# A change to a kernel

A Trainium2 kernel in raw Bass. Each change is traced through the code before it is run; then its result is given, and at the end why.

## The inputs

From the reference program:

~~~python
D_MODEL = 1024
BATCH = 1
SEQ = 512
DEPTH = 1
GLA_HEADS = 4
GLA_DK = 128
GLA_DV = 256
GLA_GATE_RANK = 16
GLA_GATE_NORM = 16.0
GLA_CHUNK = 64
SWA_HEADS = 16
SWA_KV_HEADS = 4
SWA_HEAD_DIM = 64
SWA_WINDOW = 128
SWA_BLOCK = 128
ROPE_THETA = 500000.0
ROPE_DIM = SWA_HEAD_DIM // 4
PEER_HEADS = 8
PEER_NKEYS = 128
PEER_EXPERTS = PEER_NKEYS * PEER_NKEYS
PEER_QDIM = 256
PEER_TOPK = 16
PEER_TOKEN_BLOCK = 128
NORM_EPS = 1e-6
GLA_KW = GLA_HEADS * GLA_DK
GLA_VW = GLA_HEADS * GLA_DV
SWA_QW = SWA_HEADS * SWA_HEAD_DIM
SWA_KVW = SWA_KV_HEADS * SWA_HEAD_DIM
IN_SPLITS = (GLA_KW, GLA_KW, GLA_VW, GLA_VW, GLA_GATE_RANK, SWA_QW, SWA_KVW, SWA_KVW, D_MODEL, D_MODEL)
IN_WIDTH = sum(IN_SPLITS)
IN_SPLIT_POINTS = tuple(int(v) for v in np.cumsum(IN_SPLITS)[:-1])
N_HEADS_A = 8
HEAD_DIM_A = 64
ROPE_DIM_A = HEAD_DIM_A // 4
NOPE_DIM_A = HEAD_DIM_A - ROPE_DIM_A
KV_RANK = 128
IDX_HEADS = 8
IDX_DIM = 32
IDX_ROPE_DIM = IDX_DIM // 4
TOPK_MAX = 256
N_HEADS_B = 8
def setup_inputs(seed=0):
    out = dict(first_inputs(seed))
    for name, value in second_inputs(seed + 1).items():
        if name != "x":
            out[name + "_2"] = value
    return out
def setup_inputs(seed=0):
    import zlib
    import numpy as np
    out = dict(_drawn_inputs(seed))
    spreads = {}
    factors = {'norm_mix_g': 3.385,
     'b_gk': 3.519,
     'gla_norm_g': 6.246,
     'q_norm_g': 8.0,
     'k_norm_g': 8.0,
     'attn_sinks': 64.0,
     'norm_ffn_g': 8.0,
     'w_peer_q': 3.375,
     'peer_sub_keys': 3.372,
     'peer_u': 3.667,
     'peer_v': 3.343,
     'g_mix_2': 3.458,
     'g_kv_2': 28.946,
     'g_out_a_2': 64.0,
     'g_out_b_2': 64.0,
     'g_ffn_2': 37.198}
    for name, (base, spread) in spreads.items():
        noise = np.random.default_rng([zlib.crc32(name.encode()), seed]).standard_normal(out[name].shape)
        drawn = base * np.exp(spread * noise) if base else spread * noise
        out[name] = jnp.asarray(drawn.astype(out[name].dtype))
    for name, factor in factors.items():
        out[name] = (out[name] * factor).astype(out[name].dtype)
    return out
~~~

## The kernel

This version passes the check below. Parts that the changes do not touch are left out, as marked.

~~~python
from contextlib import ExitStack
import numpy as np
import concourse.bass as bass
from concourse import mybir
F32 = mybir.dt.float32
F32R = mybir.dt.float32r
I32 = mybir.dt.int32
U32 = mybir.dt.uint32
ALU = mybir.AluOpType
ACT = mybir.ActivationFunctionType
AX = mybir.AxisListType
T, D = 512, 1024
NB = T // 128
NC = D // 128
# ... lines 15 to 20 left out
R = 2
UNIT = 2048
def const_table():
    p = np.arange(128)
    cols, at = [], {}
    def add(name, a):
        a = np.asarray(a, np.float32).reshape(128, -1)
        at[name] = (sum(c.shape[1] for c in cols), a.shape[1])
        cols.append(a)
# ... lines 30 to 49 left out
    add("one", np.ones((128, 1)))
    return np.concatenate(cols, 1), at
class Tok:
    def __init__(self, sem=None, value=None):
        self.sem, self.value, self.used = sem, value, False
class Queue:
    def __init__(self, sem):
        self.sem, self.items, self.last, self.pending = sem, [], None, []
    def __call__(self, emit, *waits, chain=True):
        waits = [w for w in flat(waits) if w is not None]
        if chain and self.last is not None:
            waits.append(self.last)
# ... lines 62 to 65 left out
        tok = Tok(self.sem)
        self.items.append((emit, waits, tok))
        self.last = tok
        return tok
    def number(self):
        n = 0
        for _, _, tok in self.items:
            if tok.sem is self.sem and tok.used:
                n += 1
                tok.value = n
    def play(self, eng):
        seen = {}
        for emit, waits, tok in self.items:
            need = {}
            for w in waits:
                k = id(w.sem)
                if w.value > need.get(k, (None, 0))[1]:
                    need[k] = (w.sem, w.value)
# ... lines 84 to 88 left out
            if tok.sem is not self.sem:
                ins.then_inc(tok.sem, 16)
            elif tok.used:
                ins.then_inc(self.sem, 1)
# ... lines 93 to 98 left out
def build(nc, inp, out, at, gbuf, hbuf, mod_d, dbg=None):
    with ExitStack() as ctx:
        def sem(name):
            return ctx.enter_context(nc.semaphore(name))
        ncst = sum(n for _, n in at.values())
        cst = ctx.enter_context(nc.sbuf_tensor("cst", [128, ncst], F32))
        Xt = ctx.enter_context(nc.sbuf_tensor("xres", [128, NB * D], F32))
        Hh = ctx.enter_context(nc.sbuf_tensor("ht_hi", [128, NC * T], F32R))
# ... lines 107 to 113 stand in the diff
        PSt = ctx.enter_context(nc.psum_tensor("ps", [128, 8 * 512], F32))
        P = Queue(sem("s_pe"))
        A = Queue(sem("s_act"))
        V = Queue(sem("s_dve"))
        G = Queue(sem("s_pool"))
        S = Queue(sem("s_sp"))
        engines = [P, A, V, G]
        def c(name):
# ... lines 122 to 124 left out
        HTh = Hh[:, :].rearrange("p (c t) -> p c t", c=NC)
        HTl = Hl[:, :].rearrange("p (c t) -> p c t", c=NC)
        ident = c("ident")
        one = c("one")
        dma_count = {}
        def dma(s, dst, src, *waits):
            dma_count[id(s)] = dma_count.get(id(s), 0) + 16
            tok = Tok(s, dma_count[id(s)])
            waits = [w for w in flat(waits) if w is not None]
            for w in waits:
                w.used = True
            S.items.append((lambda e: e.dma_start(dst, src), waits, tok))
            return tok
        def barrier(*more):
            toks = [e.last for e in engines if e.last is not None] + [m for m in flat(more)]
            for e in engines:
                e.pending = e.pending + toks
            return toks
        def at_(o, n):
            assert o + n <= SCR
            return scr[:, o:o + n]
        def parts_at(o, n):
            assert o + n <= SCR
# ... lines 148 to 154 stand in the diff
            bank_free[b] = []
            return b, PSt[:, b * 512:(b + 1) * 512], free
        slot_sem = [sem(f"s_slot{i}") for i in range(R)]
        slot_free = [[] for _ in range(R)]
        slot_open = [True] * R
        part_free = [[] for _ in range(2)]
# ... lines 161 to 166 stand in the diff
            for k in range(count):
                planned(NC * n, wcols(w, a + n * k, n), raw=raw)
        def load(m):
            i = m % R
            view = ring[:, i * UNIT:(i + 1) * UNIT]
            toks = [dma(slot_sem[i], dst(view), src, slot_free[i] if k == 0 else [])
                    for k, (dst, src) in enumerate(plan[m][1])]
            slot_open[i] = False
            loaded.append((i, view, toks))
        def split(m):
            n, _, raw = plan[m]
            i, view, tl = loaded[m]
            if raw:
                ready.append((i, view, tl))
                return
            k = part_n[0] % 2
            part_n[0] += 1
# ... lines 184 to 194 stand in the diff
                going = False
                if len(loaded) < len(plan) and slot_open[len(loaded) % R]:
                    load(len(loaded))
                    going = True
# ... lines 199 to 205 stand in the diff
        def release(i, t):
            slot_free[i], slot_open[i] = [t], True
            pump()
        def take_cols(n=256):
            k, (hi, lo), t = take()
            return k, (cview(hi, n), cview(lo, n)), t
        def evac_parts(hi, lo, src, *waits):
            t1 = A(lambda e: e.activation(hi, src, ACT.Copy), *waits, chain=False)
            t2 = V(lambda e: e.tensor_tensor(lo, src, hi.bitcast(F32), ALU.subtract), *waits, t1, chain=False)
            return [t1, t2]
        def wcols(w, a, n, o=0, width=None):
            wd = width or n
            return (lambda v: v[:, 0:NC * wd].rearrange("p (c n) -> p c n", c=NC)[:, :, o:o + n],
                    w.rearrange("(c p) n -> p c n", p=128)[:, :, a:a + n])
        s_x = [sem(f"s_x{b}") for b in range(NB)]
        def load_x(*waits):
            return [dma(s_x[b], X[:, b, :], inp["x"][0, b * 128:(b + 1) * 128, :], waits) for b in range(NB)]
        t_x = load_x()
        s_cst = sem("s_cst")
        t_cst = dma(s_cst, cst[:, :], inp["cst"])
        small_n = [0]
        def small(dst, src, *waits):
            small_n[0] += 1
            return dma(sem(f"s_small{small_n[0]}"), dst, src, *waits)
# ... lines 230 to 233 left out
        def evac(dst, src, *waits):
            evac_i[0] += 1
            if evac_i[0] % 2:
                return A(lambda e: e.activation(dst, src, ACT.Copy), *waits, chain=False)
# ... lines 238 to 242 left out
        def transposes(src, dst, n, *waits, parted=False):
            toks = []
            for j0 in range(0, n, 4):
                k = min(4, n - j0)
                b, ps, free = bank()
# ... lines 248 to 251 left out
                pv = ps[:, 0:k * 128].rearrange("p (k t) -> p k t", k=k)
                t = evac_parts(*dst(j0, k), pv, t) if parted else [evac(dst(j0, k), pv, t)]
                bank_free[b] = t
                toks += t
            return toks
        def matmuls(ps, pairs, *waits):
            n = len(pairs)
            for i, (l, r) in enumerate(pairs):
                t = P(lambda e, i=i, l=l, r=r: e.matmul(ps, l, r, start=(i == 0), stop=(i == n - 1)),
                      waits if i == 0 else [], chain=False)
            return t
        def norm_T(gain, shift, o, rows, t_gain, meanwhile=None):
# ... lines 264 to 269 left out
            if meanwhile is not None:
                meanwhile()
            tl = [None, None]
            done = []
            def parted(b, turned):
                for j0, k, ps, t in turned:
                    bank_free[k] = evac_parts(HTh[:, j0:j0 + 4, b * 128:(b + 1) * 128],
                                              HTl[:, j0:j0 + 4, b * 128:(b + 1) * 128],
# ... lines 278 to 280 left out
            for b in range(NB):
                h = hb[b % 2]
                t = V(lambda e, b=b, h=h: e.scalar_tensor_tensor(
                    out=h, in0=X[:, b, :], scalar=ss[:, b:b + 1], in1=gain, op0=ALU.mult, op1=ALU.mult),
                    t_gain, t_r, tl[b % 2], chain=False)
                if shift is not None:
                    t = V(lambda e, h=h: e.tensor_tensor(h, h, shift, ALU.add), t)
                turned = []
                for j0 in (0, 4):
                    k, ps, free = bank()
                    for j in range(4):
                        t2 = P(lambda e, j=j, j0=j0, ps=ps, h=h: e.transpose(
                            ps[:, j * 128:(j + 1) * 128], h[:, (j0 + j) * 128:(j0 + j + 1) * 128], ident),
                            t, free if j == 0 else [], chain=False)
                    turned.append((j0, k, ps, t2))
                tl[b % 2] = t2
                if before is not None:
# ... lines 298 to 301 left out
        def three(lh, ll, rh, rl):
            return [(lh, rh), (lh, rl), (ll, rh)]
        def cols_major(wv, n0, th, tw):
            b, ps, free = bank()
            t = matmuls(ps, [x for cc in range(NC) for x in three(
                wv[0][:, cc, n0:n0 + 128], wv[1][:, cc, n0:n0 + 128], HTh[:, cc, :], HTl[:, cc, :])], th, tw, free)
            return b, ps, t
        def rows_major(wv, n, blk, th, tw):
            b, ps, free = bank()
            tk = slice(blk * 128, (blk + 1) * 128)
            t = matmuls(ps[:, 0:n], [x for cc in range(NC) for x in three(
                HTh[:, cc, tk], HTl[:, cc, tk], wv[0][:, cc, 0:n], wv[1][:, cc, 0:n])], th, tw, free)
            return b, ps, t
        def cview(v, n):
            return v[:, 0:NC * n].rearrange("p (c n) -> p c n", c=NC)
        def bc(ap, shape):
            return ap.broadcast_to(shape)
        def softmax_T(SS, H, L, PT, mrow, nrow, den, sink, es, logits, pt_free, fill):
            t_e, done = [], []
            def weights(g):
                hs = slice(4 * g, 4 * g + 4)
                t = V(lambda e: e.tensor_reduce(mrow[:, hs], SS[:, hs, :], AX.X, ALU.max), logits(g))
                if sink is not None:
                    t = V(lambda e: e.tensor_tensor(mrow[:, hs], mrow[:, hs], sink[:, hs], ALU.max))
                    V(lambda e: e.tensor_tensor(es[:, hs], sink[:, hs], mrow[:, hs], ALU.subtract))
                t = V(lambda e: e.tensor_scalar(nrow[:, hs], mrow[:, hs], -1.0, None, ALU.mult))
                for h in range(4 * g, 4 * g + 4):
                    t2 = A(lambda e, h=h: e.activation(SS[:, h, :], SS[:, h, :], ACT.Exp, bias=nrow[:, h:h + 1],
                                                       accum_out=den[:, h:h + 1]), t, chain=False)
                if sink is not None:
                    t2 = A(lambda e: e.activation(es[:, hs], es[:, hs], ACT.Exp), t)
                t_e.append(t2)
            def divided(g):
                hs = slice(4 * g, 4 * g + 4)
                if sink is not None:
                    V(lambda e: e.tensor_tensor(den[:, hs], den[:, hs], es[:, hs], ALU.add), t_e[g])
                V(lambda e: e.reciprocal(den[:, hs], den[:, hs]), t_e[g])
                return V(lambda e: e.tensor_tensor(SS[:, hs, :], SS[:, hs, :],
                                                   bc(den[:, hs].unsqueeze(2), [128, 4, L]), ALU.mult))
            def turned(g, t):
                for kt in range(L // 128):
                    b, ps, free = bank()
                    for j in range(4):
                        t2 = P(lambda e, j=j, kt=kt, ps=ps: e.transpose(
                            ps[:, j * 128:(j + 1) * 128], SS[:, 4 * g + j, kt * 128:(kt + 1) * 128], ident), t,
                            free if j == 0 else [], chain=False)
                    bank_free[b] = [A(lambda e, kt=kt, ps=ps: e.activation(
                        PT[:, kt, 4 * g:4 * g + 4, :], ps.rearrange("p (k t) -> p k t", k=4), ACT.Copy), t2, pt_free,
# ... lines 350 to 369 left out
        def log_sigmoid(z, t1, dst, *waits):
            t = A(lambda e: e.activation(t1, z, ACT.Abs), waits)
# ... lines 372 to 376 left out
        def dump(name, ap, *waits):
            if dbg is not None and name in dbg:
                shp = [s for s in ap.shape]
                o = nc.dram_tensor("dbg_" + name, shp, F32, kind="ExternalOutput").ap()
                s = sem("s_dbg_" + name)
                finish.append(dma(s, o, ap, [e.last for e in engines], waits))
# ... lines 383 to 399 left out
        wa, wb = [inp[f"w_branch_{k}"].rearrange("o a b -> (o a) b") for k in "ab"]
# ... lines 401 to 418 left out
        t_g = bcast(at_(0, D), row("norm_mix_g"))
        def gla():
            gain = at_(0, D)
            th = norm_T(gain, None, D, t_x, t_g, meanwhile=pump)
            bar = barrier()
# ... lines 424 to 440 left out
            i, v, tw = take_cols(128)
# ... lines 442 to 446 left out
            for dst in (QT, KT):
                for s in range(2):
                    i, v, tw = take_cols()
# ... lines 450 to 463 left out
            for s in range(4):
                i, v, tw = take_cols()
# ... lines 466 to 500 left out
            for s in range(4):
                i, v, tw = take_cols()
# ... lines 503 to 528 left out
            for blk in range(NB):
# ... lines 530 to 534 left out
                for half in range(2):
                    lo = half * 64
# ... lines 537 to 567 left out
            OAT = at_(OAT_O, 4096).rearrange("p (c t) -> p c t", c=NC)
# ... lines 569 to 574 left out
        th, OAT, bar, turn_a = gla()
        def sliding(w1, th, OAT, bar):
# ... lines 577 to 588 left out
            MA = X.rearrange("p b d -> p (b d)").rearrange("p (c t) -> p c t", c=NC)
            def branch_a():
                sg_free = [None] * 2
                for s in range(4):
                    i, v, tw = take_cols()
                    t_s = []
                    for j in range(2):
                        b, ps, t = cols_major(v, j * 128, th, tw)
                        t = A(lambda e, ps=ps, j=j: e.activation(SG[:, j, :], ps, ACT.Sigmoid), t, sg_free[j], chain=False)
                        bank_free[b] = [t]
                        t_s.append(t)
                        if j == 1:
                            part_free[i] = [P.last]
                        yield
                    i, v, tw = take()
                    w = cview(v, 256)
                    for j in range(2):
                        b, ps, free = bank()
                        t = matmuls(ps, [(w[:, cc, j * 128:(j + 1) * 128], OAT[:, cc, :]) for cc in range(NC)], tw, free)
# ... lines 608 to 614 left out
            def fill():
                next(rest, None)
            OBT = at_(OBT_O, 4096).rearrange("p (c t) -> p c t", c=NC)
            t_gq = [bcast(gq, row("q_norm_g"), bar), bcast(gk, row("k_norm_g"), bar), bcast(snk, row("attn_sinks"), bar)]
            cs = c("cos1").rearrange("p (b j) -> p b j", b=NB).unsqueeze(2)
            sn = c("sin1").rearrange("p (b j) -> p b j", b=NB).unsqueeze(2)
            def tidy(rows, ss, gain):
# ... lines 622 to 626 left out
                V(lambda e: e.tensor_tensor(hd, hd, bc(ss.unsqueeze(3), [128, 4, 4, 64]), ALU.mult), t_gq)
                V(lambda e: e.tensor_tensor(sq.rearrange("p (b h d) -> p b h d", b=NB, h=4), hd,
                                            bc(sq2(gain), [128, 4, 4, 64]), ALU.mult))
                tmp = [TM[:, 1024 + 128 * i:1152 + 128 * i].rearrange("p (b h j) -> p b h j", b=NB, h=4) for i in range(4)]
                sh = sq.rearrange("p (b h d) -> p b h d", b=NB, h=4)
                rope(sh[:, :, :, 0:8], sh[:, :, :, 8:16], bc(cs, [128, 4, 4, 8]), bc(sn, [128, 4, 4, 8]), tmp)
                return V(lambda e: e.tensor_copy(rows, sq.rearrange("p (b n) -> p b n", b=NB)))
            def sq2(gain):
                return gain.unsqueeze(1).unsqueeze(1)
# ... lines 636 to 643 left out
            for s in range(6):
                i, v, tw = take_cols()
                tp = []
                for blk in range(NB):
                    b, ps, t = rows_major(v, 256, blk, th, tw)
                    dst = SQb[:, blk, s * 256:(s + 1) * 256] if s < 4 else SK[:, blk, (s - 4) * 256:(s - 3) * 256]
                    t = evac(dst, ps[:, 0:256], t, bar)
                    bank_free[b] = [t]
                    tp.append(t)
                part_free[i] = [P.last]
# ... lines 654 to 670 left out
            for n in range(NB):
# ... lines 672 to 675 left out
                def logits(g, n=n, L=L, SSv=SSv, k0=k0, before=before):
                    h0 = 4 * g
                    for par in range(2):
                        b, ps, free = bank()
# ... lines 680 to 684 left out
                        t = V(lambda e, ps=ps, h0=h0, par=par, L=L, SSv=SSv: e.scalar_tensor_tensor(
                            out=SSv[:, h0 + par:h0 + par + 3:2, :], in0=ps[:, 0:2 * L].rearrange("p (m k) -> p m k", m=2),
                            scalar=0.125, in1=bc(band[:, 256 - L:256].unsqueeze(1), [128, 2, L]),
# ... lines 688 to 691 left out
                for g in range(4):
                    b, ps, free = bank()
# ... lines 694 to 708 left out
            t_gain = bcast(at_(12288, D), row("norm_ffn_g"), [e.last for e in engines])
            return OBT, MA, t_gain
        OBT, MA, t_gain = sliding(w1, th, OAT, bar)
        def join(w1, th, MA, OBT):
            GT = at_(0, 4096).rearrange("p (c t) -> p c t", c=NC)
            MT = at_(4096, 4096).rearrange("p (c t) -> p c t", c=NC)
            t_gate = [None] * NC
            for s in range(4):
                i, v, tw = take_cols()
                for j in range(2):
                    n = 2 * s + j
                    b, ps, t = cols_major(v, j * 128, th, tw)
                    t_gate[n] = A(lambda e, ps=ps, n=n: e.activation(GT[:, n, :], ps, ACT.Sigmoid), t, chain=False)
                    bank_free[b] = [t_gate[n]]
                part_free[i] = [P.last]
            for s in range(4):
                i, v, tw = take()
                w = cview(v, 256)
                for j in range(2):
                    n = 2 * s + j
                    b, ps, free = bank()
                    t = matmuls(ps, [(w[:, cc, j * 128:(j + 1) * 128], OBT[:, cc, :]) for cc in range(NC)], tw, free)
# ... lines 731 to 737 left out
            for s in range(4):
                i, v, tw = take()
                w = cview(v, 256)
                for blk in range(NB):
                    b, ps, free = bank()
                    t = matmuls(ps[:, 0:256], [(MT[:, cc, blk * 128:(blk + 1) * 128], w[:, cc, :]) for cc in range(NC)],
                                t_m, tw, free)
                    xv = X[:, blk, s * 256:(s + 1) * 256]
                    t = V(lambda e, xv=xv, ps=ps: e.tensor_tensor(xv, xv, ps[:, 0:256], ALU.add), t, t_x[blk], chain=False)
                    bank_free[b] = [t]
                    rows[blk] = [t, t_m]
# ... lines 749 to 797 stand in the diff
        def modulated(part, o, o_tmp, g_name, *waits):
            mod = at_(o, 2 * D)
            gb = at_(o_tmp, D)
            t_b = bcast(mod, mod_d[3072 * part:3072 * part + 2 * D], waits)
            t_g = bcast(gb, row(g_name), waits)
            gs = mod[:, D:2 * D]
            t = V(lambda e: e.scalar_tensor_tensor(out=gs, in0=gs, scalar=1.0, in1=gb, op0=ALU.add, op1=ALU.mult),
                  t_g, t_b)
            return mod[:, 0:D], gs, t
        s_gs, s_hs, s_hl = [[sem(f"s_{n}{i}") for i in range(2)] for n in ("gs", "hs", "hl")]
        s_gl = [sem(f"s_gl{i}") for i in range(3)]
        NU = 64
        def peer(gain, shift, gate_row, rows, t_gain, keys, nq, aside, later):
            th = norm_T(gain, shift, 0 if nq == 16 else 5112, rows, t_gain)
            bar = barrier()
# ... lines 813 to 815 left out
            for s in range(nq // 2):
                i, v, tw = take_cols()
                for j in range(2):
                    b, ps, t = cols_major(v, j * 128, th, tw)
                    t = evac(QP[:, :, 2 * s + j, :], ps.rearrange("p (b t) -> p b t", b=NB), t)
                    bank_free[b] = [t]
                    t_qp.append(t)
                part_free[i] = [P.last]
# ... lines 824 to 835 left out
            HL = [at_(o + 1024 + 128 * r, 128) for r in range(2)]
            HF = [at_(o + 1280 + 128 * r, 128) for r in range(2)]
            IX = [at_(o + 1536 + 128 * r, 128) for r in range(2)]
            GA = at_(o + 1792, 128).rearrange("p (h k) -> p h k", h=8)
            sm = at_(o + 1920, 8)
            o += 2048
            RT = at_(o, 1024).rearrange("p (r t) -> p r t", r=2)
            RG = parts_at(o + 1024, 1024).rearrange("p (r t) -> p r t", r=2)
# ... lines 844 to 851 stand in the diff
            t_h, t_g, t_w = {}, {}, {}
# ... lines 853 to 873 stand in the diff
                    b, ps, free = bank()
                    n = 4 if nq == 16 else 2
                    for m in range(n):
                        j = q * n + m
                        wd = 512 // n
                        t = matmuls(ps[:, m * wd:(m + 1) * wd],
                                    [(QP[:, tb, j, :], kv(j))], t_qp, tk, free if m == 0 else [])
                    t = A(lambda e, q=q, ps=ps: e.activation(SCS[tb][:, q * 512:(q + 1) * 512], ps, ACT.Copy), t,
                          chain=False)
                    bank_free[b] = [t]
                    toks.append(t)
                if tb == NB - 1 and ik is not None:
                    release(ik, P.last)
                return toks
            def top16(n, src, work, vals, idx, cost, *waits):
# ... lines 889 to 894 left out
                for g in range(n):
                    V(lambda e, g=g: e.match_replace(work[:, g, :], vals[:, g, 0:8], src[:, g, :], GONE), chain=False)
                yield cost
                for g in range(n):
                    V(lambda e, g=g: e.max(vals[:, g, 8:16], work[:, g, :]), chain=(g == 0))
                yield cost
                for g in range(n):
                    V(lambda e, g=g: e.max_index(idx[:, g, 8:16], vals[:, g, 8:16], work[:, g, :]), chain=(g == 0))
                yield cost
            t_rt = []
            def choose():
                t_sc = [scores(tb) for tb in range(NB)]
                turned = None
                for tb in range(NB):
# ... lines 909 to 912 left out
                    V(lambda e, Tv=Tv: e.tensor_tensor(CA, bc(Tv[:, :, 0, :].unsqueeze(3), [128, 8, 16, 16]),
                                                       bc(Tv[:, :, 1, :].unsqueeze(2), [128, 8, 16, 16]), ALU.add))
# ... lines 915 to 919 left out
                    for r in range(2):
                        V(lambda e, r=r: e.tensor_copy(HF[r], HL[r].bitcast(U32)))
                        V(lambda e, r=r: e.tensor_tensor(
                            EQ, bc(HF[r].rearrange("p (h k) -> p h k", h=8).unsqueeze(3), [128, 8, 16, 16]),
                            bc(it16.unsqueeze(1).unsqueeze(1), [128, 8, 16, 16]), ALU.is_equal))
                        yield 3.0
                        V(lambda e, r=r, Fv=Fv: e.tensor_tensor(EQ, EQ, bc(Fv[:, :, r, :].unsqueeze(2), [128, 8, 16, 16]),
# ... lines 927 to 930 left out
                    t = V(lambda e: e.tensor_tensor(GA, BV, bc(BV[:, :, 0:1], [128, 8, 16]), ALU.subtract), turned)
# ... lines 932 to 934 left out
                    t_ga = V(lambda e: e.tensor_tensor(GA, GA, bc(sm.unsqueeze(2), [128, 8, 16]), ALU.mult))
                    yield 8.0
                    b, ps, free = bank()
                    for r, src in enumerate((IX[0], IX[1], GA.rearrange("p h k -> p (h k)"))):
                        turned = P(lambda e, r=r, src=src, ps=ps: e.transpose(ps[:, r * 128:(r + 1) * 128], src, ident),
                                   t_ix, t_ga, free, chain=False)
                    tk = slice(tb * 128, (tb + 1) * 128)
                    t = A(lambda e, ps=ps, tk=tk: e.activation(
                        RT[:, :, tk], ps[:, 0:256].rearrange("p (r t) -> p r t", r=2), ACT.Copy), turned, chain=False)
                    t = evac_parts(RG[:, 0, tk], RG[:, 1, tk], ps[:, 256:384], turned)
                    bank_free[b] = t + [A.last]
                    t_rt.append(t)
# ... lines 947 to 952 stand in the diff
                    return dma(s_gs[u % 2], gbuf[gs, :, u, :].rearrange("g p n -> p g n"),
                               GS[u % 2].rearrange("p (g j) t -> p g (j t)", j=4)[:, gs, :], evacuated[u])
# ... lines 955 to 962 stand in the diff
                        r = k % 4
                        tk = slice(u * 32 + k * 4, u * 32 + k * 4 + 4)
                        t = V(lambda e, r=r, tk=tk: e.tensor_tensor(
                            OH[r][:, 0:2, :, :], bc(iota.unsqueeze(1).unsqueeze(1), [128, 2, 4, 128]),
                            bc(RT[:, :, tk].unsqueeze(3), [128, 2, 4, 128]), ALU.is_equal), oh_free[r], chain=False)
# ... lines 968 to 1017 stand in the diff
            Wp = [x.rearrange("p (s j t) -> p s j t", s=2, j=2) for x in Wp]
            w_free = [t_up] * 4
            def weigh(u):
                g = u // 2
                if u % 2 == 0 and g + 1 < NU // 2:
                    fetch(g + 1)
                t_w[u] = []
                for j in range(2):
                    m = (2 * u + j) % 4
                    hv = HB[g % 2][:, m, :]
# ... lines 1028 to 1032 left out
                    t = evac_parts(Wp[u % 4][:, 0, j, :], Wp[u % 4][:, 1, j, :], hv, t, w_free[u % 4])
                    t_w[u] += t
                if u % 2:
                    hb_free[g % 2] = t_w[u]
            free8 = [bank_free[b] for b in range(8)]
            t_y = [None] * 8
            def down(u):
                i, (vh, vl), tw = take()
                vh, vl = [x.rearrange("p (j n) -> p j n", j=2) for x in (vh, vl)]
                for blk in range(NB):
                    for s in range(2):
                        b = 2 * blk + s
                        tk, sl = slice(blk * 128, (blk + 1) * 128), slice(s * 512, (s + 1) * 512)
                        pairs = [x for j in range(2) for x in three(
                            Wp[u % 4][:, 0, j, tk], Wp[u % 4][:, 1, j, tk], vh[:, j, sl], vl[:, j, sl])]
                        for k, (l, r) in enumerate(pairs):
                            t_y[b] = P(lambda e, b=b, k=k, l=l, r=r: e.matmul(
                                PSt[:, b * 512:(b + 1) * 512], l, r, start=(u == 0 and k == 0),
                                stop=(u == NU - 1 and k == 5), skip_group_check=True),
                                [t_w[u], tw] if k == 0 else [], free8[b] if u == 0 and k == 0 else [], chain=False)
                w_free[u % 4] = P.last
                part_free[i] = [P.last]
            gate = at_(0, D)
            t_gate = bcast(gate, gate_row, bar, list(t_g.values())) if gate_row is not None else None
            weigh(0)
            for u in range(NU):
                if u + 1 < NU:
# ... lines 1060 to 1064 left out
            for blk in range(NB):
                for s in range(2):
# ... lines 1067 to 1069 left out
                    if gate_row is None:
                        t = V(lambda e, xv=xv, ps=ps: e.tensor_tensor(xv, xv, ps, ALU.add), t_y[b], chain=False)
                        bank_free[b] = [t]
                    else:
                        y = at_(1024 + 512 * b, 512)
                        t = V(lambda e, ps=ps, s=s, y=y: e.tensor_tensor(y, ps, gate[:, s * 512:(s + 1) * 512], ALU.mult),
                              t_y[b], t_gate, chain=False)
                        bank_free[b] = [t]
                        t = G(lambda e, xv=xv, y=y: e.tensor_tensor(xv, xv, y, ALU.add), t, chain=False)
                    rows[blk].append(t)
            return rows, after
        def keys1():
            i, v, tw = take()
            return i, (lambda j: v[:, j * 128:(j + 1) * 128]), tw
# ... lines 1084 to 1090 stand in the diff
        t_ga1 = bcast(ga1, mod_d[2 * D:3 * D], bar, t_ms)
        def sparse(w2, th, bar):
            QA = at_(0, 2048).rearrange("p (b n) -> p b n", b=NB)
            KRP = at_(2048, 512).rearrange("p (b n) -> p b n", b=NB)
            IKP = at_(2560, 512).rearrange("p (b r n) -> p b r n", b=NB, r=4)
            RTMP = at_(3072, 1024)
            M2 = at_(8192, 1792).rearrange("p (b n) -> p b n", b=NB)
            LATN = at_(9984, 512).rearrange("p (b n) -> p b n", b=NB)
# ... lines 1099 to 1104 left out
            MIX = at_(16128, 4096).rearrange("p (b n) -> p b n", b=NB)
# ... lines 1106 to 1118 left out
            t_gkv = bcast(gkv, row("g_kv_2"), bar)
            t_pos = small(POS, inp["positions_2"], bar)
            t_wuv = small(WUV, inp["w_uv_2"].rearrange("o r h d -> (o r) (h d)"), bar)
            t_z = G(lambda e: e.memset(WUK, 0.0))
            t_z2 = G(lambda e: e.memset(KRP, 0.0))
            uk = inp["w_uk_2"].rearrange("(j r) n k -> r n j k", r=2)
# ... lines 1125 to 1127 left out
            V(lambda e: e.tensor_tensor(a3(ANG), bc(PF.unsqueeze(2), [128, NB, 12]), bc(c("inv").unsqueeze(1), [128, NB, 12]),
                                        ALU.mult))
            V(lambda e: e.tensor_scalar(KK, ANG, 1.0 / TWO_PI, MAGIC, ALU.mult, ALU.add))
            V(lambda e: e.tensor_scalar(KK, KK, MAGIC, None, ALU.subtract))
# ... lines 1132 to 1146 left out
            def rows_to(dst, n, toks):
                i, (hi, lo), tw = take()
                for blk in range(NB):
                    b, ps, t = rows_major((cview(hi, n), cview(lo, n)), n, blk, th, tw)
                    t = evac(dst[:, blk, :], ps[:, 0:n], t)
                    bank_free[b] = [t]
                    toks.append(t)
                part_free[i] = [P.last]
# ... lines 1155 to 1171 left out
            t_rqa = rope(QAh[:, :, :, 0:8], QAh[:, :, :, 8:16], bc(ca.unsqueeze(2), [128, 4, 8, 8]),
                         bc(sa.unsqueeze(2), [128, 4, 8, 8]), tmp4(256, "p (b h j) -> p b h j", b=4, h=8), t_cos, t_qa, t_m2)
            t_riq = rope(IQh[:, :, :, 0:4], IQh[:, :, :, 4:8], bc(ci.unsqueeze(2), [128, 4, 8, 4]),
                         bc(si.unsqueeze(2), [128, 4, 8, 4]), tmp4(128, "p (b h j) -> p b h j", b=4, h=8))
# ... lines 1176 to 1196 left out
            for n in range(NB):
                L = 128 * (n + 1)
                SS = at_(0, 8 * L).rearrange("p (h k) -> p h k", h=8)
                PT = at_(4096, 8 * L).rearrange("p (k h q) -> p k h q", h=8, q=128)
                tok = slice(n * 128, n * 128 + 128)
                t_ql = []
                for par in range(2):
                    b, ps, free = bank()
# ... lines 1205 to 1210 left out
                    t_ql.append(t)
# ... lines 1212 to 1214 left out
                else:
                    am = AM[:, 0:L]
                    rl_free = [None, None]
                    for h in range(8):
                        b, ps, free = bank()
                        lo = (h % 4) * 32
                        t = matmuls(ps[:, 0:L], [(IQT[lo:lo + 32, h // 4, tok], IKT[lo:lo + 32, 0:L])], free)
# ... lines 1222 to 1237 left out
                def logits(g, n=n, L=L, SS=SS, am=am, t_am=t_am, before=before, tok=tok, t_ql=t_ql):
                    for h in range(4 * g, 4 * g + 4):
                        lo = (h % 2) * 64
                        b, ps, free = bank()
                        t = matmuls(ps[:, 0:L], [(QL[:, h, :], LATT[:, 0:L]),
                                                 (QAT[lo:lo + 64, h // 2, tok], KRT[lo:lo + 64, 0:L])], t_ql, free)
# ... lines 1244 to 1250 left out
                for hh in range(2):
                    b, ps, free = bank()
# ... lines 1253 to 1263 left out
            bar = barrier()
            return M2, MIX, bar
        M2, MIX, bar = sparse(w2, th, bar)
        def forgetting(w2, th, M2, MIX, bar):
# ... lines 1268 to 1292 left out
            for k, dst in enumerate((QBT, KBT)):
                for s in range(2):
                    i, v, tw = take_cols()
# ... lines 1296 to 1302 left out
            for s in range(2):
                i, v, tw = take_cols()
# ... lines 1305 to 1313 left out
            for n in range(NB):
                L = 128 * (n + 1)
                SS = at_(0, 8 * L).rearrange("p (h k) -> p h k", h=8)
                PT = at_(4096, 8 * L).rearrange("p (k h q) -> p k h q", h=8, q=128)
                tok = slice(n * 128, n * 128 + 128)
                def logits(g, n=n, L=L, SS=SS, before=before, tok=tok):
                    for h in range(4 * g, 4 * g + 4):
                        lo = (h % 2) * 64
# ... lines 1322 to 1338 left out
            bar = barrier()
            return bar
        bar = forgetting(w2, th, M2, MIX, bar)
        def mixed(MIX, ga1, bar):
# ... lines 1343 to 1363 left out
            for s in range(4):
                i, v, tw = take()
# ... lines 1366 to 1392 left out
        for b in range(NB):
            t_n = V(lambda e, b=b: e.scalar_tensor_tensor(out=X[:, b, :], in0=X[:, b, :], scalar=ssf[:, b:b + 1], in1=gf,
                                                          op0=ALU.mult, op1=ALU.mult), t, t_gf, chain=False)
            finish.append(dma(sem(f"s_out{b}"), out[0, b * 128:(b + 1) * 128, :], X[:, b, :], t_n))
# ... lines 1397 to 1402 left out
        def _(e):
            S.play(e)
            for w in finish:
                e.wait_ge(w.sem, w.value)
# ... lines 1407 to 1443 left out
def make(nc, sent, at, dbg=None):
    inp = {k: nc.dram_tensor(f"in_{k}", v.shape, mybir.dt.from_np(v.dtype), kind="ExternalInput").ap()
# ... lines 1446 to 1449 left out
    mod_d = nc.dram_tensor("mod_d", (6 * D,), F32, kind="Internal").ap()
# ... lines 1451 to 1459 left out
~~~

## The check

Each version is built for the chip and then run in the instruction-level simulator with its race detector on. The run must end, and the outputs must be finite and agree with the reference within bounds. A version can fail by a data race, a semaphore race, a deadlock, NaN or inf, wrong values, a read of memory that it has not written, or a refusal by the build. The simulator fills memory that was never written with NaN and refuses most reads of bytes that still belong to an earlier tile.

## Change 1, to the kernel above

~~~diff
--- before.py
+++ after.py
@@ -107,7 +107,7 @@
         Hl = ctx.enter_context(nc.sbuf_tensor("ht_lo", [128, NC * T], F32R))
         ring = ctx.enter_context(nc.sbuf_tensor("ring", [128, R * UNIT], F32))
         parts = ctx.enter_context(nc.sbuf_tensor("parts", [128, 2 * 2 * UNIT], F32R))
-        SCR = 26624
+        SCR = 26632
         with nc.sbuf_tensor("scr_parts", [128, SCR], F32R) as scr_r:
             pass
         scr = ctx.enter_context(nc.sbuf_tensor("scr", [128, SCR], F32))
@@ -148,7 +148,10 @@
             return scr_r[:, o:o + n]
         bank_free = [[] for _ in range(8)]
         bank_at = [0]
+        held = set()
         def bank():
+            while bank_at[0] % 8 in held:
+                bank_at[0] += 1
             b = bank_at[0] % 8
             bank_at[0] += 1
             free = bank_free[b]
@@ -161,6 +164,7 @@
         part_n = [0]
         plan, loaded, ready = [], [], []
         at_unit = [-1]
+        put_off, lows = [False], []
         def planned(n, *pieces, raw=False):
             plan.append((n, pieces, raw))
         def plan_cols(w, a, count, n=256, raw=False):
@@ -184,11 +188,17 @@
             hi = parts[:, 2 * k * UNIT:2 * k * UNIT + n]
             lo = parts[:, (2 * k + 1) * UNIT:(2 * k + 1) * UNIT + n]
             t1 = A(lambda e: e.activation(hi, view[:, 0:n], ACT.Copy), tl, part_free[k], chain=False)
-            t2 = V(lambda e: e.tensor_tensor(lo, view[:, 0:n], hi.bitcast(F32), ALU.subtract), tl, t1, part_free[k],
-                   chain=False)
-            slot_free[i], slot_open[i] = [t1, t2], True
+            free, toks = part_free[k], [t1]
             part_free[k] = []
-            ready.append((k, (hi, lo), [t1, t2]))
+            ready.append((k, (hi, lo), toks))
+            def low():
+                toks.append(V(lambda e: e.tensor_tensor(lo, view[:, 0:n], hi.bitcast(F32), ALU.subtract), tl, t1, free,
+                              chain=False))
+                slot_free[i], slot_open[i] = toks, True
+            if put_off[0]:
+                lows.append(low)
+            else:
+                low()
         def pump():
             going = True
             while going:
@@ -199,7 +209,12 @@
                 if len(ready) < len(loaded) and len(ready) <= at_unit[0] + 1:
                     split(len(ready))
                     going = True
+        def catch_up():
+            while lows:
+                lows.pop(0)()
+            pump()
         def take():
+            catch_up()
             at_unit[0] += 1
             pump()
             return ready[at_unit[0]]
@@ -749,49 +764,50 @@
                 release(i, P.last)
             return rows
         rows = join(w1, th, MA, OBT)
-        s_mw, s_mb, s_md = [[sem(f"s_{n}{k}") for k in range(2)] for n in ("mw", "mb", "md")]
+        s_mw, s_mb, s_md = [[sem(f"s_{n}{k}") for k in range(m)] for n, m in (("mw", 2), ("mb", 4), ("md", 2))]
         def modulation(o, o_c, bar):
             ct = at_(o_c, 8)
             mw = [at_(o + 1024 * k, 1024).rearrange("p (c n) -> p c n", c=NC) for k in range(2)]
             tm = at_(o + 2048, 1024).rearrange("p (c n) -> p c n", c=NC)
-            bd = [at_(o + 3072 + 256 * k, 256) for k in range(2)]
-            md = [at_(o + 3584 + 256 * k, 256) for k in range(2)]
+            bd = [at_(o + 3072 + 128 * k, 128) for k in range(4)]
+            md, sums = [[at_(o + 3584 + 256 * j + 128 * k, 128) for k in range(2)] for j in range(2)]
             t_c = small(ct, inp["c_2"], bar)
             t_c = A(lambda e: e.activation(ct, ct, ACT.Silu), t_c)
             wa = inp["w_ada_2"].rearrange("o (c p) n -> p (o c) n", p=128)
-            w_free, b_free, stored, t_w, t_b = [bar, bar], [bar, bar], [None, None], [None, None], [None, None]
-            tm_free = None
+            w_free, b_free, stored, t_w, t_b = [bar, bar], [bar] * 4, [None, None], [None, None], [None] * 4
+            sum_free = [None, None]
             def fetch(s):
-                t_w[s % 2] = dma(s_mw[s % 2], mw[s % 2], wa[:, :, 128 * s:128 * s + 128], w_free[s % 2])
-                if s % 2 == 0:
-                    k = s // 2 % 2
-                    t_b[k] = dma(s_mb[k], bd[k][0:1, :], inp["b_ada_2"][:, 128 * s:128 * s + 256], b_free[k])
+                cols = slice(128 * s, 128 * s + 128)
+                t_w[s % 2] = dma(s_mw[s % 2], mw[s % 2], wa[:, :, cols], w_free[s % 2])
+                t_b[s % 4] = dma(s_mb[s % 4], bd[s % 4][0:1, :], inp["b_ada_2"][:, cols], b_free[s % 4])
             def close(s, b, ps, t):
-                k, h = s // 2 % 2, s % 2 * 128
-                t = V(lambda e: e.tensor_tensor(
-                    md[k][0:1, h:h + 128], ps[0:1, 0:128], bd[k][0:1, h:h + 128], ALU.add),
-                    t, t_b[k], stored[k], chain=False)
+                k = s % 2
+                t = V(lambda e: e.tensor_tensor(md[k][0:1, :], ps[0:1, 0:128], bd[s % 4][0:1, :], ALU.add),
+                      t, t_b[s % 4], stored[k], chain=False)
                 bank_free[b] = [t]
-                if s % 2:
-                    b_free[k] = t
-                    stored[k] = dma(s_md[k], mod_d.rearrange("(o n) -> o n", o=1)[:, 128 * s - 128:128 * s + 128],
-                                    md[k][0:1, :], t)
+                held.discard(b)
+                b_free[s % 4] = t
+                stored[k] = dma(s_md[k], mod_d.rearrange("(o n) -> o n", o=1)[:, 128 * s:128 * s + 128],
+                                md[k][0:1, :], t)
             fetch(0)
+            fetch(1)
             summed = None
             for s in range(48):
-                w = mw[s % 2]
-                w_free[s % 2] = G(lambda e, w=w: e.tensor_tensor(tm, w, bc(ct.unsqueeze(2), [128, NC, 128]), ALU.mult),
-                                  t_c, t_w[s % 2], tm_free)
-                for n in (4, 2, 1):
-                    t = G(lambda e, n=n: e.tensor_tensor(tm[:, 0:n, :], tm[:, 0:n, :], tm[:, n:2 * n, :], ALU.add))
+                k = s % 2
+                w_free[k] = G(lambda e, k=k: e.tensor_tensor(tm, mw[k], bc(ct.unsqueeze(2), [128, NC, 128]), ALU.mult),
+                              t_c, t_w[k])
+                for n in (4, 2):
+                    G(lambda e, n=n: e.tensor_tensor(tm[:, 0:n, :], tm[:, 0:n, :], tm[:, n:2 * n, :], ALU.add))
+                t = G(lambda e, k=k: e.tensor_tensor(sums[k], tm[:, 0, :], tm[:, 1, :], ALU.add), sum_free[k])
                 yield
                 if summed is not None:
                     close(*summed)
-                if s + 1 < 48:
-                    fetch(s + 1)
+                if s + 2 < 48:
+                    fetch(s + 2)
                 b, ps, free = bank()
-                tm_free = matmuls(ps[0:1, 0:128], [(one, tm[:, 0, :])], t, free)
-                summed = s, b, ps, tm_free
+                sum_free[k] = t = matmuls(ps[0:1, 0:128], [(one, sums[k])], t, free)
+                held.add(b)
+                summed = s, b, ps, t
             close(*summed)
             t_ms.extend(stored)
         t_ms = []
@@ -844,8 +860,9 @@
             WT = at_(o + 2048, 2048).rearrange("p (r j t) -> p r j t", r=2, j=2)
             GS = [at_(4096 * r, 4096).rearrange("p (i t) -> p i t", t=32) for r in range(2)]
             OH = [parts_at(8192 + 2048 * r, 2048).rearrange("p (s q n) -> p s q n", s=4, q=4) for r in range(4)]
+            HS = [at_(16384 + 512 * r, 512).rearrange("p (m q i) -> p m q i", m=2, q=2) for r in range(4)]
             GB = [at_(12288 + 2048 * r, 2048).rearrange("p (b j t) -> p b j t", b=16, j=4) for r in range(3)]
-            HB = [at_(SCR - 4096 + 2048 * r, 2048).rearrange("p (j t) -> p j t", j=4) for r in range(2)]
+            HB = [at_(22528 + 2048 * r, 2048).rearrange("p (j t) -> p j t", j=4) for r in range(2)]
             ik, kv, tk = keys()
             it16 = c("iota")[:, 0:16]
             iota = c("iota")
@@ -853,21 +870,26 @@
             def keep(u):
                 t_h[u] = dma(s_hs[u % 2], hbuf[u // 2][:, 1024 * (u % 2):1024 * (u % 2) + 1024],
                              WT[:, u % 2, :, :].rearrange("p j t -> p (j t)"), t_h[u])
-            def up(u):
-                i, (uh, ul), tw = take()
+            unit = {}
+            def up(u, j):
+                if j == 0:
+                    unit[u] = take()
+                    if u > 0:
+                        keep(u - 1)
+                    t_h[u] = []
+                else:
+                    catch_up()
+                i, (uh, ul), tw = unit[u]
                 uh, ul = [x.rearrange("p (c j n) -> p c j n", c=NC, j=2) for x in (uh, ul)]
-                if u > 0:
-                    keep(u - 1)
-                t_h[u] = []
-                for j in range(2):
-                    b, ps, free = bank()
-                    t = matmuls(ps, [x for cc in range(NC) for x in three(
-                        uh[:, cc, j, :], ul[:, cc, j, :], HTh[:, cc, :], HTl[:, cc, :])], tw, free)
-                    t = A(lambda e, j=j, ps=ps: e.activation(WT[:, u % 2, j, :], ps, ACT.Gelu),
-                          t, t_h[u - 2] if u > 1 else bar, chain=False)
-                    bank_free[b] = [t]
-                    t_h[u].append(t)
-                part_free[i] = [P.last]
+                b, ps, free = bank()
+                t = matmuls(ps, [x for cc in range(NC) for x in three(
+                    uh[:, cc, j, :], ul[:, cc, j, :], HTh[:, cc, :], HTl[:, cc, :])], tw, free)
+                t = A(lambda e: e.activation(WT[:, u % 2, j, :], ps, ACT.Gelu),
+                      t, t_h[u - 2] if u > 1 else bar, chain=False)
+                bank_free[b] = [t]
+                t_h[u].append(t)
+                if j == 1:
+                    part_free[i] = [P.last]
             def scores(tb):
                 toks = []
                 for q in range(4):
@@ -947,6 +969,12 @@
             def spread():
                 routed = [P.last, V.last, t_rt]
                 oh_free = [routed] * 4
+                hs_free = [routed] * 4
+                adding = []
+                def add(u, k, r, t):
+                    gv = GS[u % 2][:, :, 4 * k:4 * k + 4].rearrange("p i t -> p t i")
+                    hs_free[r] = evacuated[u] = V(lambda e: e.tensor_tensor(
+                        gv, gv, HS[r].rearrange("p m q i -> p (m q) i"), ALU.add), t, chain=False)
                 gs_free = [routed] * 2
                 def store(u, m):
                     gs = slice(8 * m, 8 * m + 8)
@@ -955,8 +983,12 @@
                 evacuated = {}
                 for u in range(17):
                     for k in range(8):
-                        if u > 0 and k % 2 == 0:
-                            gs_free[(u - 1) % 2] = t_g[u - 1] = store(u - 1, k // 2)
+                        if u == 16 and adding:
+                            add(*adding.pop(0))
+                        if u > 0 and k % 2 == 0 and k > 0:
+                            gs_free[(u - 1) % 2] = t_g[u - 1] = store(u - 1, k // 2 - 1)
+                        if u > 0 and k == 7:
+                            gs_free[(u - 1) % 2] = t_g[u - 1] = store(u - 1, 3)
                         if u == 16:
                             yield 0
                             continue
@@ -968,50 +1000,58 @@
                         t = G(lambda e, r=r, tk=tk: e.tensor_tensor(
                             OH[r][:, 2:4, :, :], bc(OH[r][:, 1:2, :, :].bitcast(F32), [128, 2, 4, 128]),
                             bc(RG[:, :, tk].bitcast(F32).unsqueeze(3), [128, 2, 4, 128]), ALU.mult), t, chain=False)
-                        b, ps, free = bank()
-                        for q in range(4):
-                            t2 = matmuls(ps[:, q * 128:(q + 1) * 128],
-                                         [(OH[r][:, 0, q, :], OH[r][:, 2 + p, q, :]) for p in range(2)],
-                                         t, free if q == 0 else [])
+                        t_hs = []
+                        for m in range(2):
+                            b, ps, free = bank()
+                            pv = ps.rearrange("p (q s i) -> p q s i", q=2, s=2)
+                            for q in range(2):
+                                t2 = matmuls(pv[:, q, :, :], [(OH[r][:, 0, 2 * m + q, :], OH[r][:, 2:4, 2 * m + q, :])],
+                                             t, free if q == 0 else [])
+                            A(lambda e, u=u, k=k, m=m, pv=pv: e.activation(
+                                GS[u % 2][:, :, 4 * k + 2 * m:4 * k + 2 * m + 2].rearrange("p i t -> p t i"),
+                                pv[:, :, 0, :], ACT.Copy), t2, gs_free[u % 2], chain=False)
+                            t3 = A(lambda e, r=r, m=m, pv=pv: e.activation(HS[r][:, m, :, :], pv[:, :, 1, :], ACT.Copy),
+                                   t2, hs_free[r], chain=False)
+                            bank_free[b] = [t3]
+                        adding.append((u, k, r, t3))
+                        if len(adding) > 2:
+                            add(*adding.pop(0))
                         oh_free[r] = t2
-                        t3 = A(lambda e, u=u, k=k, ps=ps: e.activation(
-                            GS[u % 2][:, :, 4 * k:4 * k + 4].rearrange("p i t -> p t i"),
-                            ps.rearrange("p (t i) -> p t i", t=4), ACT.Copy), t2, gs_free[u % 2], chain=False)
-                        bank_free[b] = [t3]
                         yield GROUP
-                    evacuated[u] = t3
-            spare = 8.0
-            GROUP = spare / 4
+            spare = 4.0
+            GROUP = spare / 2
             at_u, owed = 0, 0.0
             for work in (choose, spread):
+                put_off[0] = work is spread
                 for cost in work():
                     owed += cost
                     while owed >= spare:
                         owed -= spare
-                        if at_u < NU:
-                            up(at_u)
+                        if at_u < 2 * NU:
+                            up(at_u // 2, at_u % 2)
                             at_u += 1
-                            next(aside, None)
-                            if work is choose:
+                            if at_u % 2 == 0:
                                 next(aside, None)
-            assert at_u < NU - 1
+            put_off[0] = False
+            assert at_u < 2 * NU - 4
             gb_free, hb_free, t_gb, t_hb = [None] * 3, [None] * 2, [None] * 3, [None] * 2
             def fetch(g):
                 t_gb[g % 3] = dma(s_gl[g % 3], GB[g % 3].rearrange("p b j t -> p (b j t)"),
                                   gbuf[g].rearrange("p b n -> p (b n)"), gb_free[g % 3], list(t_g.values()))
                 t_hb[g % 2] = dma(s_hl[g % 2], HB[g % 2].rearrange("p j t -> p (j t)"), hbuf[g], hb_free[g % 2],
                                   t_h[2 * g], t_h[2 * g + 1])
-            while at_u < NU:
-                if at_u == NU - 1:
+            while at_u < 2 * NU:
+                if at_u == 2 * NU - 2:
                     for _ in aside:
                         pass
                     bar = [P.last, A.last, V.last, G.last, t_ms]
                     gb_free, hb_free = [bar] * 3, [bar] * 2
-                up(at_u)
-                if at_u == NU - 1:
+                up(at_u // 2, at_u % 2)
+                if at_u == 2 * NU - 2:
                     fetch(0)
                 at_u += 1
-                next(aside, None)
+                if at_u % 2 == 0:
+                    next(aside, None)
             keep(NU - 1)
             t_up = P.last
             Wp = [Hh[:, 2048 * r:2048 * r + 2048] for r in range(2)] + [Hl[:, 2048 * r:2048 * r + 2048] for r in range(2)]
@@ -1084,7 +1124,7 @@
         def modulation1():
             return modulated(0, 4096, 6144, "g_mix_2", P.last, A.last, V.last, t_ms)
         rows, (sh1, gs1, t_mod) = peer(at_(12288, D), None, None, rows, t_gain, keys1, 16,
-                                       modulation(SCR - 4096, 18312, [e.last for e in engines]), modulation1)
+                                       modulation(22528, 26624, [e.last for e in engines]), modulation1)
         th = norm_T(gs1, sh1, 0, rows, t_mod)
         bar = barrier()
         ga1 = at_(SCR - 1024, D)
~~~

### Trace

1. The hunks in order.
   - `SCR` goes from 26624 to 26632 columns.
   - `held` makes `bank()` skip banks.
   - `split` may defer the lo half to `low()`, kept in `lows`. `catch_up` runs it from `take` and `up`.
   - `modulation` gets four `bd` slots, two 128-wide `md`, two `sums`, four `s_mb` semaphores, and prefetch by two.
   - `HS` appears at 16384..18432, and `HB` is written as 22528.
   - `up(u, j)` does half a unit.
   - `spread` uses two banks per group, with hi into `GS`, lo into `HS` and a later V add. Stores move to k = 2, 4, 6, 7.
   - The pacing counts half units.
   - `ct` moves to 26624. `ga1`, through `SCR`, moves to 25608..26632.

2. Space. The printed tensors besides `cst` are X, Hh, Hl and ring at 16384 B each (65536), parts 32768, and scr 26632*4 = 106528, in all 204832. The Trainium skill's SBUF page gives about 208 KiB usable, so about 8000 B or 2000 columns remain for `cst`. Before the change it was 8 columns more. The visible constants are 128- or 256-wide and smaller. The full table is left out, but only 32 B are lost.

3. Can `take` return a unit without its lo token? With `put_off` true, take(u) first runs low(u), which opens slot u%2, and `pump` loads u+2. At that point len(ready)=u+1 and the old at_unit+1=u, so no split happens inside `catch_up`. Then at_unit=u and split(u+1) leaves its low pending. up(u,1) calls `catch_up`, so low(u+1) is emitted and u+3 loads. ready[u+1] was therefore complete before take(u+1). `toks` is one shared list, and V's token is appended before `matmuls` flattens it. Every unit is one ahead, so the invariant holds at the choose/spread switch too, where nothing was pending.

4. Part reuse. split(u+1) captures `part_free[k]`, set by up(u-1,1) to `[P.last]`. That call precedes take(u). `low` waits on the captured `free`, `tl` and `t1`. The slot stays closed until `low`, so no DMA overwrites `view`.

5. Could a deferred low close a cycle? Every wait names a token already created. All queues follow creation order, so each wait points backward, and no deadlock follows.

6. Modulation layout, relative to o=22528: mw 0..2048, tm ..3072, bd 3072+128k ..3584, md 3584 and 3712, sums 3840 and 3968 ..4096. The end is 26624, where `ct` takes 8 columns to exactly 26632, and `at_` admits that.

7. Modulation trips.
   - s=0: mul from mw[0]; additions 4, 2; sums[0]; yield; fetch(2) into mw[0] waits for w_free[0], the mul; bd[2] waits for `bar`; matmul.
   - s=1: after the yield close(0) reads bd[0]; fetch(3).
   - s=2: close(1); fetch(4) uses bd[0], and b_free[0] is close(0). The slot for s+2 was closed at s-1 in every trip.
   - s=47: no fetch; close(47) follows the loop.

   Does removing `tm_free` expose `tm`? P now reads `sums`, never `tm`. The next mul chains on the last G instruction. sums[k] waits for `sum_free[k]`, the matmul two steps earlier. md[k] waits for its previous store. s_md[0] and s_md[1] each end on a cumulative token in `t_ms`.

8. Held bank. Between `bank()` and `close`, `bank_free[b]` is empty. `held.add(b)` makes other callers skip b, and close restores `[t]` and discards. At most one bank is held, so the while loop ends. The aside generator is drained at at_u=126, before `free8` is taken.

9. Does `HS` hit live bytes? HL starts at o+1024 and `sm` at o+1920, eight wide. The old `ct` at 18312 matches o=16384, giving sm 18304..18312 and RT at 18432, WT 20480..22528. The defining lines are left out, though this fits HB at 22528. HL, HF, IX, GA and sm belong to `choose`. `hs_free` begins as `[P.last, V.last, t_rt]`, which orders A's first writes after V's use and P's transposes. GB[2] shares these bytes, and its DMA waits on `bar` containing V.last and A.last. The old `ct` would have been overwritten by HS, and it has moved.

10. Spread matmul. `pv` is [128, q2, s2, i128]. The output pv[:, q] is 256 columns. The moving operand OH[:, 2:4, 2m+q, :] is [128,2,128], and the stationary operand is the one-hot slice. Each has start and stop, so no group remains open while the next `first_mm` clears bits. Columns t=4k+2m+q agree in A's GS write, in HS (m q) and in `gv`. hi plus lo equals the former two-matmul sum. A reads PSUM and writes fp32 SBUF; V's add takes two SBUF operands at partition 0. All are legal.

11. The add lag. After (u-1,7), `adding` holds k=6 and 7. (u,0) pops 6, (u,1) pops 7, then at k=2 store(u-1,0) waits on `evacuated[u-1]`, the add for 7. At u=16 the head-of-loop pops at k=0 and k=1 do the same before k=2. Stores cover m=0,1,2 at 2,4,6 and m=3 at 7. For HS reuse at k, adds through k-3 are emitted, so `hs_free[k%4]` is the add for k-4.

12. Ordering inside `GS`. The add waits on t3, the last A of the group. The GS copies for both m precede it on A, which the skill's tensor page calls strict FIFO. V's add for k-2 and A's copy for k run together in one buffer but on different 4-column groups t. The bytes are disjoint, though interleaved. Unit u+2 waits for `gs_free`, the fourth store, at a cumulative semaphore value covering all four.

13. PSUM reuse in spread: `bank_free[b]=[t3]` follows both A reads of that bank, and t3 waits for the last matmul. V no longer touches those banks.

14. `up` halves. keep(u-1) runs after t_h[u-1] has both tokens. j=1 of u still sees t_h[u-2] as the store. The lambda captures that call's locals. For at_u=126, `bar` precedes up(63,0); fetch(0) follows it, and t_h[0], t_h[1] are store tokens. up(63,1) writes only WT, outside GB and HB.

15. Pacing. Spread contributes 128*2/4 = 64 halves, the former 32 units. The assertion `at_u < 2 * NU - 4` permits total cost below 496, where 504 was the old limit. Some costs in `choose` are left out; only a narrow window would trip it.

16. `ga1` overlaps the old `ct` columns, but its DMA waits on `bar` and `t_ms`, after all G reads. `modulated` waits on `t_ms` as well.

17. Weighing. No certain fault appears. The riskiest new access is V's in-place add into GS beside A's copies. It is closed by t3 and the disjoint t columns, with the store closed by `evacuated[u]`. Remaining doubt lies in the unseen costs and region offsets. The forecast is a pass.

Verdict before the run: it passes the check (chance of passing: 83 in 100).

### Result

The version passed the check.

## Why change 1 passed

A near version failed with a data race:

~~~text
PsumBankConflict: PSUM bank conflict (core 0): PE WRITE(ps) and the earlier DVE READ(ps) both use PSUM bank 6, partitions 0-31, and nothing orders them: the earlier instruction is DVE instruction #1047 and engine PE is only synchronized with DVE instructions through #1044.
Prior Instruction I-8640 : DVE TensorTensor wait:S[s_md1]>=192 out=[dt.float32@scr_set+26240:[[26632, 1], [1, 128]]] in=[dt.float32@ps_set+3072:[[4096, 1], [1, 128]], dt.float32@scr_set+25728:[[26632, 1], [1, 128]]] op=AluOpType.add  update:S[s_dve]++1
[cut]
~~~

From that version to this one:

~~~diff
--- before.py
+++ after.py
@@ -149,5 +149,8 @@
         bank_free = [[] for _ in range(8)]
         bank_at = [0]
+        held = set()
         def bank():
+            while bank_at[0] % 8 in held:
+                bank_at[0] += 1
             b = bank_at[0] % 8
             bank_at[0] += 1
@@ -783,4 +786,5 @@
                       t, t_b[s % 4], stored[k], chain=False)
                 bank_free[b] = [t]
+                held.discard(b)
                 b_free[s % 4] = t
                 stored[k] = dma(s_md[k], mod_d.rearrange("(o n) -> o n", o=1)[:, 128 * s:128 * s + 128],
@@ -803,4 +807,5 @@
                 b, ps, free = bank()
                 sum_free[k] = t = matmuls(ps[0:1, 0:128], [(one, sums[k])], t, free)
+                held.add(b)
                 summed = s, b, ps, t
             close(*summed)
~~~

The place most easily broken is the PSUM bank that `modulation` leaves open. It takes a bank, issues its matmul, and emits the DVE read in `close` only after the next `yield`. Meanwhile `bank_free[b]` is empty, so a second taker of b gets nothing to wait for.

In `spread`, one aside step now spans two half units. That is four groups of two banks plus one bank for each half `up`: 10 `bank()` calls. Eight banks exist, so without a guard the eighth call returns b. Before the change the span was four one-bank groups plus two, or 6 calls.

`held.add(b)` with `while bank_at[0] % 8 in held` skips b until `held.discard(b)`, which runs after `bank_free[b] = [t]` records the read.

The near version lacks exactly these lines. Its message names a DVE read at `ps_set+3072` (bank 6) and `scr_set+25728`, which is `bd[1]`. The wait `S[s_md1]>=192` means 12 earlier stores, so this is `close` for s = 25. A PE write to bank 6 was ordered with DVE only through #1044, not #1047. The message does not name the PE instruction. It is likely a matmul of `spread` or `up` that took the bank before `close` was emitted. The code and the message decide this.

On a chip. No chip run of this version is shown, and a pass in the simulator leaves that open.

The trace in hindsight. The forecast was right. Step 8 decided it: it names the empty `bank_free[b]` and the skip. It does not count the 10 calls, and step 17 ranks the `GS` add as riskier.

Step 3 is false in "take(u) first runs low(u)". During `spread`, low(u) already ran in `catch_up` of up(u-1,1), so `lows` is empty at take(u); its conclusion still holds.

Step 7 is false in "closed at s-1 in every trip". Trips 0 and 1 fetch into unused `bd` slots guarded by `bar`, and trips 46 and 47 fetch nothing.

Step 13 is false in "V no longer touches": before the change only A read those group banks.

Step 16 is false in "overlaps the old `ct` columns": the old `ct` stood at 18312, as step 9 says, and `ga1` at 25608..26632 overlaps the new `ct` at 26624..26632. Its waits on `bar` and `t_ms` are as stated.

Steps 2, 9 and 15 leaned on left-out lines (the constant table, the value of `o`, the costs in `choose`). The pass settles the fit and the assertion for this build.

To carry over. When a generator keeps a PSUM bank across a `yield` before recording its reader, count the `bank()` calls that other work makes in that span. Recount when groups take more banks or the generator is advanced less often, and look for a line that withholds the bank once the count reaches eight.
